# Re-timing of the side jobs hosted under the first two tiles of layer 1

A Trainium2 kernel in raw Bass, reviewed for correctness before it was run.

## The reference

~~~python
import jax, jax.numpy as jnp
from jax import lax
import numpy as np
D_MODEL = 1024
BATCH = 1
SEQ = 512
DEPTH = 2
GRID_W = 64
CTX_LEN = 256
HEAD_DIM = 64
A_HEADS = 8
A_KV_HEADS = 2
C_HEADS = 8
C_KV_HEADS = 2
WINDOW = 128
BLOCK = 128
BRANCH_WIDTH = A_HEADS * HEAD_DIM
B_WIDTH = BRANCH_WIDTH
CONV_W = 3
N_BRANCH = 3
N_MOD = 6
ROPE_THETA = 10000.0
PEER_HEADS = 8
N_KEYS = 128
N_EXPERTS = N_KEYS * N_KEYS
PEER_TOPK = 16
PEER_QDIM = 256
PEER_BLOCK = 128
IN_COLS = (A_HEADS + 2 * A_KV_HEADS + C_HEADS + 2 * C_KV_HEADS) * HEAD_DIM + 3 * B_WIDTH + N_BRANCH * D_MODEL
DEEPNORM_ALPHA = (2 * DEPTH) ** 0.25
DEEPNORM_BETA = (8 * DEPTH) ** -0.25
LN_EPS = 1e-6
RMS_EPS = 1e-6
NEG_INF = -1e30
ATTN_SCALE = HEAD_DIM ** -0.5
kernel_name = 'hybrid_dit_gqa_conv_swa_peer'
def _in_splits():
    sizes = (A_HEADS * HEAD_DIM, A_KV_HEADS * HEAD_DIM, A_KV_HEADS * HEAD_DIM,
             C_HEADS * HEAD_DIM, C_KV_HEADS * HEAD_DIM, C_KV_HEADS * HEAD_DIM,
             B_WIDTH, B_WIDTH, B_WIDTH, N_BRANCH * D_MODEL)
    return [int(v) for v in np.cumsum(sizes)[:-1]]
def layer_norm(x, g, b):
    xf = x.astype(jnp.float32)
    mu = jnp.mean(xf, axis=-1, keepdims=True)
    xc = xf - mu
    var = jnp.mean(xc * xc, axis=-1, keepdims=True)
    return (xc * lax.rsqrt(var + LN_EPS) * g + b).astype(x.dtype)
def rms_norm(x, g):
    xf = x.astype(jnp.float32)
    return (xf * lax.rsqrt(jnp.mean(xf * xf, axis=-1, keepdims=True) + RMS_EPS) * g).astype(x.dtype)
def modulate(x, shift, scale):
    return x * (1 + scale) + shift
def axial_rope(n_tok):
    rows = n_tok // GRID_W
    row = jnp.repeat(jnp.arange(rows, dtype=jnp.int32), GRID_W)
    col = jnp.tile(jnp.arange(GRID_W, dtype=jnp.int32), rows)
    quarter = HEAD_DIM // 4
    inv_freq = ROPE_THETA ** (-jnp.arange(quarter, dtype=jnp.float32) / quarter)
    ang = jnp.stack([row, col], axis=-1).astype(jnp.float32)[..., None] * inv_freq
    return jnp.cos(ang), jnp.sin(ang)
def apply_rope(x, cos, sin):
    xr = x.astype(jnp.float32).reshape(*x.shape[:-1], 2, 2, HEAD_DIM // 4)
    x1, x2 = xr[..., 0, :], xr[..., 1, :]
    c = cos[None, :, None]
    s = sin[None, :, None]
    out = jnp.stack([x1 * c - x2 * s, x2 * c + x1 * s], axis=-2)
    return out.reshape(x.shape).astype(x.dtype)
def to_blocks(x):
    b, l = x.shape[:2]
    return jnp.moveaxis(x.reshape(b, l // BLOCK, BLOCK, *x.shape[2:]), 1, 0)
def from_blocks(x):
    nb, b = x.shape[:2]
    return jnp.moveaxis(x, 0, 1).reshape(b, nb * BLOCK, *x.shape[3:])
def dense_gqa(q, k, v, sink_g=None):
    s = jnp.einsum('bqkgd,bskd->bkgqs', q, k).astype(jnp.float32) * ATTN_SCALE
    if sink_g is not None:
        s_sink = jnp.broadcast_to(sink_g.astype(jnp.float32)[None, :, :, None, None], s.shape[:-1] + (1,))
        p = jax.nn.softmax(jnp.concatenate([s, s_sink], axis=-1), axis=-1)[..., :-1]
    else:
        p = jax.nn.softmax(s, axis=-1)
    return jnp.einsum('bkgqs,bskd->bqkgd', p.astype(v.dtype), v)
def banded_attention(q, k, v, k_ctx, v_ctx, sink_g):
    s_len = q.shape[1]
    pad = ((0, 0), (BLOCK, BLOCK), (0, 0), (0, 0))
    def band(t):
        tb = to_blocks(jnp.pad(t, pad))
        return jnp.concatenate([tb[:-2], tb[1:-1], tb[2:]], axis=2)
    valid = jnp.pad(jnp.ones((s_len,), jnp.bool_), (BLOCK, BLOCK)).reshape(-1, BLOCK)
    valid = jnp.concatenate([valid[:-2], valid[1:-1], valid[2:]], axis=1)
    rel = jnp.arange(3 * BLOCK)[None, :] - BLOCK - jnp.arange(BLOCK)[:, None]
    in_win = jnp.abs(rel) <= WINDOW
    n_loc = 3 * BLOCK
    n_ctx = k_ctx.shape[1]
    def blk(args):
        qb, kb, vb, vmask = args
        s_loc = jnp.einsum('bqkgd,bskd->bkgqs', qb, kb).astype(jnp.float32) * ATTN_SCALE
        s_loc = jnp.where(in_win & vmask[None, :], s_loc, NEG_INF)
        s_ctx = jnp.einsum('bqkgd,bskd->bkgqs', qb, k_ctx).astype(jnp.float32) * ATTN_SCALE
        s_sink = jnp.broadcast_to(sink_g.astype(jnp.float32)[None, :, :, None, None], s_ctx.shape[:-1] + (1,))
        p = jax.nn.softmax(jnp.concatenate([s_loc, s_ctx, s_sink], axis=-1), axis=-1).astype(vb.dtype)
        return (jnp.einsum('bkgqs,bskd->bqkgd', p[..., :n_loc], vb)
                + jnp.einsum('bkgqs,bskd->bqkgd', p[..., n_loc:n_loc + n_ctx], v_ctx))
    out = lax.map(blk, (to_blocks(q), band(k), band(v), valid))
    return from_blocks(out)
def short_conv(xb, gb, gc, w):
    z = gc * xb
    half = CONV_W // 2
    zp = jnp.pad(z, ((0, 0), (half, half), (0, 0)))
    n = z.shape[1]
    y = sum(w[i] * zp[:, i:i + n] for i in range(CONV_W))
    return gb * y
def merge_branches(ya, yb, yc, gate_logits, w_branch, w_out):
    gates = jax.nn.sigmoid(gate_logits).reshape(*gate_logits.shape[:-1], N_BRANCH, D_MODEL)
    m = sum(gates[..., i, :] * (y @ w_branch[i]) for i, y in enumerate((ya, yb, yc)))
    return m @ w_out
def token_mixer(h_lat, h_ctx, w_in, q_g, k_g, conv_w, sink, w_branch, w_out, cos, sin, need_ctx):
    bsz, s_len, _ = h_lat.shape
    c_len = h_ctx.shape[1]
    g_a = A_HEADS // A_KV_HEADS
    g_c = C_HEADS // C_KV_HEADS
    splits = _in_splits()
    def heads(t, n):
        return t.reshape(*t.shape[:-1], n, HEAD_DIM)
    qa, ka, va, qc, kc, vc, xb, gb, gc, glog = jnp.split(h_lat @ w_in, splits, axis=-1)
    qa_x, ka_x, va_x, qc_x, kc_x, vc_x, xb_x, gb_x, gc_x, glog_x = jnp.split(h_ctx @ w_in, splits, axis=-1)
    qa = apply_rope(rms_norm(heads(qa, A_HEADS), q_g), cos, sin).reshape(bsz, s_len, A_KV_HEADS, g_a, HEAD_DIM)
    ka = apply_rope(rms_norm(heads(ka, A_KV_HEADS), k_g), cos, sin)
    va = heads(va, A_KV_HEADS)
    ka_x = rms_norm(heads(ka_x, A_KV_HEADS), k_g)
    va_x = heads(va_x, A_KV_HEADS)
    k_all = jnp.concatenate([ka_x, ka], axis=1)
    v_all = jnp.concatenate([va_x, va], axis=1)
    ya = from_blocks(lax.map(lambda qb: dense_gqa(qb, k_all, v_all), to_blocks(qa)))
    ya = ya.reshape(bsz, s_len, A_HEADS * HEAD_DIM)
    sink_g = sink.reshape(C_KV_HEADS, g_c)
    qc = apply_rope(heads(qc, C_HEADS), cos, sin).reshape(bsz, s_len, C_KV_HEADS, g_c, HEAD_DIM)
    kc = apply_rope(heads(kc, C_KV_HEADS), cos, sin)
    vc = heads(vc, C_KV_HEADS)
    kc_x = heads(kc_x, C_KV_HEADS)
    vc_x = heads(vc_x, C_KV_HEADS)
    yc = banded_attention(qc, kc, vc, kc_x, vc_x, sink_g).reshape(bsz, s_len, C_HEADS * HEAD_DIM)
    yb = short_conv(xb, gb, gc, conv_w)
    y_lat = merge_branches(ya, yb, yc, glog, w_branch, w_out)
    if need_ctx:
        qa_x = rms_norm(heads(qa_x, A_HEADS), q_g).reshape(bsz, c_len, A_KV_HEADS, g_a, HEAD_DIM)
        ya_x = dense_gqa(qa_x, ka_x, va_x).reshape(bsz, c_len, A_HEADS * HEAD_DIM)
        qc_x = heads(qc_x, C_HEADS).reshape(bsz, c_len, C_KV_HEADS, g_c, HEAD_DIM)
        yc_x = dense_gqa(qc_x, kc_x, vc_x, sink_g).reshape(bsz, c_len, C_HEADS * HEAD_DIM)
        yb_x = short_conv(xb_x, gb_x, gc_x, conv_w)
        y_ctx = merge_branches(ya_x, yb_x, yc_x, glog_x, w_branch, w_out)
    else:
        y_ctx = None
    return y_lat, y_ctx
def peer(h, w_pq, sub_keys, u_tab, v_tab):
    shape = h.shape
    blocks = h.reshape(-1, PEER_BLOCK, D_MODEL)
    half = PEER_QDIM // 2
    def blk(xb):
        q = (xb @ w_pq).reshape(PEER_BLOCK, PEER_HEADS, 2, half)
        s = jnp.einsum('thpd,hpnd->thpn', q, sub_keys).astype(jnp.float32)
        s1, i1 = lax.top_k(s[:, :, 0], PEER_TOPK)
        s2, i2 = lax.top_k(s[:, :, 1], PEER_TOPK)
        cand = (s1[..., :, None] + s2[..., None, :]).reshape(PEER_BLOCK, PEER_HEADS, PEER_TOPK * PEER_TOPK)
        cand_idx = (i1[..., :, None] * N_KEYS + i2[..., None, :]).reshape(PEER_BLOCK, PEER_HEADS, PEER_TOPK * PEER_TOPK)
        top, pos = lax.top_k(cand, PEER_TOPK)
        expert = jnp.take_along_axis(cand_idx, pos, axis=-1)
        g = jax.nn.softmax(top, axis=-1).astype(xb.dtype)
        u = jnp.take(u_tab, expert, axis=0)
        v = jnp.take(v_tab, expert, axis=0)
        a = jax.nn.gelu(jnp.einsum('td,thkd->thk', xb, u), approximate=False) * g
        return jnp.einsum('thk,thkd->td', a, v)
    return lax.map(blk, blocks).reshape(shape)
def setup_inputs(seed: int = 0) -> dict:
    key = jax.random.key(seed)
    ks = jax.random.split(key, 21)
    L = DEPTH
    D = D_MODEL
    def nrm(k, shape, scale):
        return jax.random.normal(k, shape, jnp.float32) * scale
    return {
        'x': nrm(ks[0], (BATCH, SEQ, D), 1.0),
        'c': nrm(ks[1], (BATCH, D), 1.0),
        'ctx': nrm(ks[2], (BATCH, CTX_LEN, D), 1.0),
        'c_ctx': nrm(ks[3], (D,), 1.0),
        'w_mod': nrm(ks[4], (L, D, N_MOD * D), 0.5 * D ** -0.5),
        'b_mod': nrm(ks[5], (L, N_MOD * D), 0.02),
        'w_in': nrm(ks[6], (L, D, IN_COLS), D ** -0.5),
        'q_norm': 1.0 + nrm(ks[7], (L, HEAD_DIM), 0.02),
        'k_norm': 1.0 + nrm(ks[8], (L, HEAD_DIM), 0.02),
        'conv_w': nrm(ks[9], (L, CONV_W, B_WIDTH), CONV_W ** -0.5),
        'sink': nrm(ks[10], (L, C_HEADS), 0.5),
        'w_branch': nrm(ks[11], (L, N_BRANCH, BRANCH_WIDTH, D), DEEPNORM_BETA * BRANCH_WIDTH ** -0.5),
        'w_out': nrm(ks[12], (L, D, D), DEEPNORM_BETA * D ** -0.5),
        'ln1_g': 1.0 + nrm(ks[13], (L, D), 0.02),
        'ln1_b': nrm(ks[14], (L, D), 0.02),
        'w_pq': nrm(ks[15], (L, D, PEER_HEADS * PEER_QDIM), D ** -0.5),
        'sub_keys': nrm(ks[16], (L, PEER_HEADS, 2, N_KEYS, PEER_QDIM // 2), (PEER_QDIM // 2) ** -0.5),
        'u_tab': nrm(ks[17], (L, N_EXPERTS, D), D ** -0.5),
        'v_tab': nrm(ks[18], (L, N_EXPERTS, D), DEEPNORM_BETA * PEER_HEADS ** -0.5),
        'ln2_g': 1.0 + nrm(ks[19], (L, D), 0.02),
        'ln2_b': nrm(ks[20], (L, D), 0.02),
    }
def reference(x, c, ctx, c_ctx, w_mod, b_mod, w_in, q_norm, k_norm, conv_w, sink, w_branch, w_out,
              ln1_g, ln1_b, w_pq, sub_keys, u_tab, v_tab, ln2_g, ln2_b):
    s_len = x.shape[1]
    cos, sin = axial_rope(s_len)
    alpha = DEEPNORM_ALPHA
    for layer in range(DEPTH):
        need_ctx = layer < DEPTH - 1
        mod = (jax.nn.silu(c) @ w_mod[layer] + b_mod[layer])[:, None, :]
        mod_x = jax.nn.silu(c_ctx) @ w_mod[layer] + b_mod[layer]
        sh1, sc1, g1, sh2, sc2, g2 = jnp.split(mod, N_MOD, axis=-1)
        xsh1, xsc1, xg1, xsh2, xsc2, xg2 = jnp.split(mod_x, N_MOD, axis=-1)
        y, y_x = token_mixer(modulate(x, sh1, sc1), modulate(ctx, xsh1, xsc1), w_in[layer],
                             q_norm[layer], k_norm[layer], conv_w[layer], sink[layer],
                             w_branch[layer], w_out[layer], cos, sin, need_ctx)
        x = layer_norm(alpha * x + g1 * y, ln1_g[layer], ln1_b[layer])
        f = peer(modulate(x, sh2, sc2), w_pq[layer], sub_keys[layer], u_tab[layer], v_tab[layer])
        x = layer_norm(alpha * x + g2 * f, ln2_g[layer], ln2_b[layer])
        if need_ctx:
            ctx = layer_norm(alpha * ctx + xg1 * y_x, ln1_g[layer], ln1_b[layer])
            f_x = peer(modulate(ctx, xsh2, xsc2), w_pq[layer], sub_keys[layer], u_tab[layer], v_tab[layer])
            ctx = layer_norm(alpha * ctx + xg2 * f_x, ln2_g[layer], ln2_b[layer])
    return x
_drawn_inputs = setup_inputs
def setup_inputs(seed=0):
    import zlib
    import numpy as np
    out = dict(_drawn_inputs(seed))
    spreads = {}
    factors = {'ctx': 8.0, 'c_ctx': 7.128, 'b_mod': 7.952, 'q_norm': 8.0, 'k_norm': 8.0, 'sink': 64.0}
    for name, (base, spread) in spreads.items():
        noise = np.random.default_rng([zlib.crc32(name.encode()), seed]).standard_normal(out[name].shape)
        drawn = base * np.exp(spread * noise) if base else spread * noise
        out[name] = __import__('jax').numpy.asarray(drawn.astype(out[name].dtype))
    for name, factor in factors.items():
        out[name] = (out[name] * factor).astype(out[name].dtype)
    return out
~~~

## The kernel before

This version passed the check below.

Parts that the change does not touch are left out, as marked.

~~~python
from contextlib import ExitStack
import concourse.bass as bass
from concourse import mybir
P = 128
D = 1024
KD = D // P
LAYERS = 2
LAT, CTX = 4, 2
TILES = LAT + CTX
TOK = TILES * P
HD = 64
HEADS = 8
KV = 2
BW = HEADS * HD
BC = BW // P
SCALE = HD ** -0.5
ALPHA = (2 * LAYERS) ** 0.25
EPS = 1e-6
NEG = -1e30
LOWEST = -3.4e38
PH = 8
TOPK = 16
NK = 128
EXPERTS = NK * NK
PAIR = 2 * TOPK
UR, VR = 6, 8
NS = 3
LEAD = 3
LAG = 2
BEHIND = 36
EARLY = 12
ORDER = [(0, 4), (0, 5), (0, 0), (0, 1), (0, 2), (0, 3), (1, 0), (1, 1), (1, 2), (1, 3)]
FIRST = (0, TILES)
COUNT = (TILES, LAT)
KEYS = [(0, (4, 5)), (0, (2, 3)), (0, (0, 1)), (1, (4, 5)), (1, (0, 1)), (1, (2,)), (1, (3,))]
LATE = 6
FOLDED = (0, 6)
QUERIES = [(0, 4, False), (0, 0, False), (0, 2, True), (1, 0, False), (1, 2, True)]
CONVS = [(0, 4, 2, 256, 0), (0, 0, 2, 258, 0), (0, 2, 0, 258, 2), (1, 0, 2, 258, 0), (1, 2, 0, 258, 2)]
EDGES = {("xt", 1, 0): 1, ("xt", 2, 1): 2, ("qx", 2): 3, ("xt", 4, 1): 4, ("xt", 5, 0): 5, ("qx", 4): 6}
EDGES_FOR_CONV = (0, 1, 3, 5, 6)
BRANCHES = (1, 2, 0)
GROUP_CHUNKS = ((0, 1, 2, 3, 4, 5), (0, 1, 2, 3, 4, 5), (0, 1, 2, 3)) * 2 + ((4, 5), (4, 5))
OPENING = (0, 3, 2, 5, 1, 4)
SPLIT = 6
SH1, SC1, G1, SH2, SC2, G2 = range(6)
MODS = 12
BY_PRODUCT = (0, 1, 2, 3) + tuple(range(MODS + 4, 2 * MODS))
BLOCKS = [(0, b) for b in range(16, 48)] + [(1, b) for b in range(16)]
GROUPS_BY_DOT = len(BLOCKS) // 4
ASKED_TOGETHER = ((4, 5), (8, 9))
ENDED_TOGETHER = ((4, 5), (8, 9))
TEAMS = ((0,), (1,), (2, 3), (4, 5), (6, 7), (8, 9))
F32 = mybir.dt.float32
U32 = mybir.dt.uint32
ALU = mybir.AluOpType
ACT = mybir.ActivationFunctionType
AX = mybir.AxisListType.X
T_G1, T_L1G, T_L1B, T_G2, T_L2G, T_L2B, NROWS = 0, 2, 3, 4, 6, 7, 8
E_G2, E_L2G, E_L2B = range(3)
ROWS = ((E_G2, T_G2 + 1, 0), (E_L2G, T_L2G, 0), (E_L2B, T_L2B, 0), (E_G2, T_G2, 0),
        (E_G2, T_G2, 1), (E_L2G, T_L2G, 1), (E_L2B, T_L2B, 1))
def rows_for_end(n):
    return 3 if n < 2 else 4 if n < 6 else 7
def asks(n):
    return all(n != second for _, second in ASKED_TOGETHER)
def asked_with(n):
    return next((second for first, second in ASKED_TOGETHER if first == n), None)
def queries_asked(j):
    return sum(PH for n in range(j // PH) if asks(n)) + (j % PH if asks(j // PH) else 0)
def ended_with(m):
    return next((pair for pair in ENDED_TOGETHER if m in pair), (m,))
def team_of(m):
    g = next(g for g, tiles in enumerate(TEAMS) if m in tiles)
    return g, TEAMS[g].index(m)
def keys_job(j):
    tiles = KEYS[j][1]
    return ([[("xt", j, i)] for i in range(len(tiles))] + [[("kvp", j, part)] for part in range(4)] + [[("kvv", j)]]
            + [[("kvr", j, i)] for i in range(len(tiles))] + [[("kvt", j)]])
def queries_job(j):
    return ([[("qx", j)]] + [[("qp", j, 0, part)] for part in range(4)] + [[("qs", j), ("qp", j, 1, 0)]]
            + [[("qr", j, 0, 0), ("qp", j, 1, 1)], [("qr", j, 0, 1), ("qp", j, 1, 2)], [("qp", j, 1, 3)], [("qt", j, 0)]]
            + [[("qr", j, 1, 0)], [("qr", j, 1, 1)], [("qt", j, 1)]])
def conv_job(j):
    return [[("cv", j, st)] for st in range(16)]
def attention(pairs):
    out = [[] for _ in range(4 * len(pairs) + 3)]
    for i, (m, q) in enumerate(pairs):
        out[4 * i].append(("sc", m, q))
        for off, kind in ((0, "va"), (2, "yc")):
            if i:
                out[4 * i + off].append((kind,) + pairs[i - 1])
        for off, kind in ((1, "mx"), (2, "ex"), (3, "rs"), (3, "tp"), (3, "ev")):
            out[4 * i + off].append((kind, m, q))
    out[-3].append(("va",) + pairs[-1])
    out[-1].append(("yc",) + pairs[-1])
    return out
def near_part(*tiles):
    return attention([(m, q) for m in tiles for q in range(4)])
def attention_alone(m):
    order = ("sc4 sc5 mx4 ex4 mx5 rs4 tp4 ev4 ex5 sc6 rs5 tp5 ev5 va4 mx6 yc4 sc7 ex6 va5 mx7 yc5 rs6 tp6 ev6 ex7 "
             "va6 rs7 yc6 tp7 ev7 va7 yc7").split()
    return [[(s[:2], m, int(s[2:]))] for s in order]
def merge_first(g):
    out = []
    tiles = TEAMS[g]
    for e in range(6):
        for part in GROUP_CHUNKS[e]:
            out.append([("gp", g, e, part)])
            if e % 3 and part == 1:
                out[-1] += [("ml", m, e - 1) for m in tiles]
            if part == 4:
                out[-1] += [("sg", m, e) for m in tiles]
        if e % 3 == 2:
            out[-1] += [("sg", m, e) for m in tiles]
    return out
def merge_opening():
    out = []
    for at, e in enumerate(OPENING):
        for part in GROUP_CHUNKS[e]:
            out.append([("gp", 0, e, part)])
            if at and OPENING[at - 1] % 3 < 2 and part == 1:
                out[-1].append(("ml", 0, OPENING[at - 1]))
            if part == 4:
                out[-1].append(("sg", 0, e))
        if e % 3 == 2:
            out[-1].append(("sg", 0, e))
    return out + [[("ml", 0, OPENING[-1])]]
def merge_last(m):
    out = [[("ga", m, 0, 0)], [("ga", m, 0, 1)], [("ga", m, 1, 0), ("mk", m, 0)], [("ga", m, 1, 1)],
           [("mt", m, 0), ("mk", m, 1)], [("wo", m, 0)], [("wo", m, 1)], [("mt", m, 1), ("wo", m, 2)]]
    out += [[("wo", m, 3)], [("wo", m, 4)], [("rw", m, 0), ("wo", m, 5)], [("wo", m, 6)], [("rc", m), ("wo", m, 7)]]
    return out + [[("on", m, 0)], [("rw", m, 1), ("on", m, 1)]] + [[("on", m, st)] for st in range(2, 7)]
def merge_last_of_two(a, b):
    out = [[("ga", a, 0, 0)], [("ga", a, 0, 1)], [("ga", a, 1, 0), ("mk", a, 0), ("mk", b, 0)], [("ga", a, 1, 1)],
           [("mt", a, 0), ("mt", b, 0), ("mk", a, 1), ("mk", b, 1)], [("mt", a, 1), ("mt", b, 1)], [("rw", a, 0)], [("rc", a)]]
    out += [[("wo", a, k)] for k in range(KD)]
    out += [[("on", b, 0), ("on", a, 0)], [("rw", a, 1), ("on", a, 1)]] + [[("on", a, st)] for st in range(2, 7)]
    return out + [[("on", b, st)] for st in range(1, 7)]
def opening():
    out = [[("xp", 0, 0)], [("xp", 0, 1)]] + modulations(range(4)) + [[("xt", 0, 0)], [("xt", 0, 1)]]
    cv = iter(conv_job(0))
    keys, asked = keys_job(0), queries_job(0)
    def conv(*beside):
        return next(cv) + list(beside)
    out += keys[2:6]
    out += [conv(("kvv", 0)), conv(("kvr", 0, 0)), conv(("kvr", 0, 1)), conv(), conv(), [("kvt", 0)]]
    out += asked[1:5] + [[("qs", 0), ("qp", 0, 1, 0)], [("qr", 0, 0, 0), ("qp", 0, 1, 1)], [("qr", 0, 0, 1), ("qp", 0, 1, 2)],
                         [("qp", 0, 1, 3)]]
    out += [conv(), [("qt", 0, 0)], conv(("qr", 0, 1, 0)), conv(("qr", 0, 1, 1)), [("qt", 0, 1)]] + list(cv)
    beside = merge_opening()
    near = attention([(0, q) for q in range(8)])
    for i in range(max(len(near), len(beside))):
        if i < len(beside):
            out.append(beside[i])
        if i < len(near):
            out.append(near[i])
    out += merge_last(0)
    long = [g for g in out if any(d[0] in ("kvp", "cv", "qp", "gp", "wo") for d in g)]
    for i in range(len(BLOCKS)):
        long[1 + i * (len(long) - 9) // len(BLOCKS)].append(("md", i))
    last = next(i for i, g in enumerate(out) if ("md", 31) in g)
    out[last].append(("tab", 0))
    return out
def modulations(which):
    which = list(which)
    return ([[("mod", b, 0)] + ([("mod", which[i - 1], 1)] if i else []) for i, b in enumerate(which)]
            + [[("mod", which[-1], 1)]])
def plan():
    out = []
    def alone(groups):
        for g in groups:
            out.append((None, list(g)))
    def spread_over(at, groups, lo, hi):
        for i, g in enumerate(groups):
            at.setdefault(lo + i * (hi - lo) // len(groups), []).extend(g)
    def lead(n):
        l = ORDER[n][0]
        alone([[("turn", n)]])
        for jj, st in ((0, 0), (0, 1), (0, 2), (1, 0), (0, 3), (1, 1), (1, 2), (0, 4), (2, 0), (1, 3), (2, 1), (2, 2), (1, 4)):
            alone([[("lead", l, jj, st)]])
            if (jj, st) == (0, 2):
                alone([[("hn", n)]])
    def ending(*tiles):
        far = attention([(m, q) for m in tiles for q in range(4, 8)])
        return far + (merge_last(*tiles) if len(tiles) == 1 else merge_last_of_two(*tiles))
    alone(opening())
    lead(0)
    def hosted(n):
        at = {}
        def put(groups, lo, hi):
            spread_over(at, groups, lo, hi)
        if n == 0:
            put(near_part(1) + merge_first(1) + ending(1), 0, 62)
            put(keys_job(1), 62, 74)
            put([[("turn", 1)], [("row", 0)], [("row", 1)], [("row", 2)]], 74, 78)
            put(keys_job(2) + queries_job(1) + conv_job(1), 78, 126)
        elif n == 1:
            put(near_part(2, 3) + merge_first(2) + ending(2), 0, 84)
            put([[("turn", 2)]], 84, 85)
            put(ending(3), 86, 126)
        elif n == 2:
            put(queries_job(2)[0:1], 0, 1)
            put(queries_job(2)[1:] + conv_job(2), 10, 40)
            put(near_part(4, 5), 44, 78)
            put([[("turn", 3)], [("row", 3)]], 78, 80)
            put(merge_first(3), 82, 126)
        elif n == 3:
            put(ending(4, 5), 0, 66)
            put(keys_job(3), 66, 82)
            put([[("turn", 4)], [("turn", 5)]], 82, 85)
            put(modulations(BY_PRODUCT[4:]), 84, 126)
        elif n == 4:
            put(keys_job(4) + queries_job(3), 46, 80)
            put(near_part(6), 90, 126)
        elif n == 5:
            put([[("tab", 1)]], 20, 21)
            put(keys_job(5) + conv_job(3), 42, 66)
            put(near_part(7) + merge_first(4), 70, 128)
        elif n == 6:
            put([[("nk", 0)]], 0, 1)
            put(ending(7), 1, 26)
            put(queries_job(4)[0:1], 26, 27)
            put(queries_job(4)[1:] + conv_job(4), 33, 68)
            put([[("turn", 7)], [("row", 4)], [("row", 5)], [("row", 6)]], 74, 78)
            put(near_part(8, 9) + merge_first(5)[0:16], 79, 126)
        elif n == 7:
            put(merge_first(5)[16:], 0, 28)
            put(ending(8, 9), 28, 82)
            put([[("turn", 8)], [("turn", 9)]], 82, 85)
        if n + 1 < FIRST[ORDER[n][0]] + COUNT[ORDER[n][0]]:
            put([[("hn", n + 1)]], 127, 128)
        return at
    for l in range(LAYERS):
        for S in range(P * COUNT[l] + BEHIND + 8):
            n = FIRST[l] + S // P
            at = hosted(n) if S % P == 0 and S // P < COUNT[l] else at if S % P else {}
            out.append(((l, S), at.get(S % P, [])))
        if l == 0:
            alone(keys_job(LATE) + attention_alone(SPLIT) + merge_last(SPLIT))
            lead(SPLIT)
    return out
ENDS = {"kvt": "kv", "on": "out", "turn": "turn", "hn": "hn", "row": "row", "tab": "tab", "sg": "sg", "ml": "ml", "mt": "mt",
        "ev": "ev", "yc": "yc", "mod": "mod", "qt": "q", "cv": "cv", "nk": "nk"}
LAST = {"on": 6, "mod": 1, "qt": 1, "cv": 15}
def stages_before(steps):
    count = dict.fromkeys(ENDS.values(), 0)
    out = {}
    for _, beside in steps:
        for d in beside:
            out[d] = dict(count)
            if d[0] in ENDS and (d[0] not in LAST or d[2] == LAST[d[0]]):
                count[ENDS[d[0]]] += 1
    return out
def number_among(steps):
    count, out = {}, {}
    for _, beside in steps:
        for d in beside:
            count[d[0]] = out[d] = count.get(d[0], 0) + 1
    return out
def chunk_counts(steps):
    used, n = {}, 0
    for at, beside in steps:
        if at:
            l, S = at
            i, k = divmod(S, TOPK)
            j = PH * FIRST[l] + i
            if k in (8, 9) and i + LEAD < PH * COUNT[l] and asks((j + LEAD) // PH):
                n += 1
                used["q", j + LEAD, k - 8] = n
        for d in beside:
            if d[0] == "mod" and d[2] == 0:
                n += 4
            elif d[0] in ("kvp", "qp", "gp", "ga", "wo") or d[0] == "cv" and d[2] % 4 < 3:
                n += 1
            elif d[0] == "lead" and d[3] == 0:
                n += 2
                used["q", PH * FIRST[d[1]] + d[2], 1] = n
            used[d] = n
    return used
def chunk_order(steps):
    out = []
    for at, beside in steps:
        if at:
            l, S = at
            i, k = divmod(S, TOPK)
            j = PH * FIRST[l] + i
            if k in (8, 9) and i + LEAD < PH * COUNT[l] and asks((j + LEAD) // PH):
                out.append(("q", j + LEAD, k - 8))
        for d in beside:
            if d[0] == "mod" and d[2] == 0:
                out += [("mod", d[1], part) for part in range(4)]
            elif d[0] in ("kvp", "qp", "gp", "ga", "wo"):
                out.append(d)
            elif d[0] == "cv" and d[2] % 4 < 3:
                out.append(("cv", d[1], 3 * (d[2] // 4) + d[2] % 4))
            elif d[0] == "lead" and d[3] == 0:
                out += [("q", PH * FIRST[d[1]] + d[2], part) for part in range(2)]
    return out
def couples(order):
    place, last = [], []
    opened = {}
    for n, d in enumerate(order):
        couple = d[:-1] + (d[-1] // 2,)
        if d[-1] % 2 == 0:
            opened[couple] = len(last)
            last.append(n)
        u = opened[couple]
        last[u] = n
        place.append((u, d[-1] % 2))
    return place, [n + 1 for n in last]
def slots():
    m_at, u_at, v_at, users = {}, {}, {}, {}
    turns = {"u": 0, "v": 0}
    def take(ring, size, who):
        slot = (ring, turns[ring] % size)
        turns[ring] += 1
        earlier = users.setdefault(slot, [])
        earlier.append(who)
        return slot + (len(earlier), earlier[-2] if len(earlier) > 1 else None)
    for i in range(len(BLOCKS)):
        m_at[i] = take("v", VR, ("block_dots", 2 * i + 2))
    for l in range(LAYERS):
        r0, n = P * FIRST[l], P * COUNT[l]
        for S in range(n + BEHIND):
            if S < n:
                u_at[r0 + S] = take("u", UR, ("dots_done", r0 + S + 1))
            if S >= BEHIND:
                row = r0 + S - BEHIND
                ring = "u" if S >= n and (S - n) % (UR + VR) >= VR else "v"
                v_at[row] = take(ring, UR if ring == "u" else VR, ("v_used", row + 1))
    return m_at, u_at, v_at
class Chain:
    def __init__(self, eng, sem):
        self.eng, self.sem, self.k = eng, sem, 0
    def inc(self, ins):
        ins.then_inc(self.sem, 1)
        self.k += 1
    def wait(self):
        self.eng.wait_ge(self.sem, self.k)
class Waits:
    def __init__(self, eng, sems):
        self.eng, self.sems, self.seen = eng, sems, {}
    def wait_ge(self, name, n):
        if n > self.seen.get(name, 0):
            self.eng.wait_ge(self.sems[name], n)
            self.seen[name] = n
def hybrid_dit_peer(nc, x, ctx, cc, c_rows, w_mod, w_modt, b_mod, w_qkv, q_norm, k_norm, conv_w, sink, w_conv, w_gb,
                    w_out, ln, w_pq, sub_keys, u_tab, v_tab, rope_c, rope_s, out):
    with ExitStack() as stack:
        def sb(name, shape, dt=F32):
            return stack.enter_context(nc.sbuf_tensor(name, shape, dt))
        def sem(name):
            return stack.enter_context(nc.semaphore(name))
        x_all = sb("x_all", [P, TILES, D])
        rows = sb("rows", [P, 3, D])
        cols = sb("cols", [P, LAYERS, KD, NROWS])
        wring = sb("wring", [P, NS, 2 * D])
        keys = sb("keys", [P, 2 * PH, P])
        ur = sb("ur", [P, UR, D])
        vr = sb("vr", [P, VR, D])
        hn = sb("hn", [P, D])
        hT = sb("hT", [P, KD, 2, P])
        spread = sb("spread", [P, 2, PAIR, 32])
        kT = sb("kT", [P, 2, TOK])
        vals = sb("vals", [P, 2, TILES, P])
        ident = sb("ident", [P, P])
        iota16 = sb("iota16", [P, TOPK])
        pick_mask = sb("pick_mask", [P, 8, 32])
        tri = sb("tri", [P, 2, P])
        ropec = sb("ropec", [P, LAT, HD])
        ropes = sb("ropes", [P, LAT, HD])
        qn = sb("qn", [P, LAYERS, HD])
        kn = sb("kn", [P, LAYERS, HD])
        sinks = sb("sinks", [P, LAYERS, HEADS])
        nsink = sb("nsink", [P, LAYERS, HEADS])
        convw = sb("convw", [P, LAYERS, BC, 3])
        ccol = sb("ccol", [P, KD, 2])
        csig = sb("csig", [P, KD, 2])
        csilu = sb("csilu", [P, KD, 32])
        bias_t = sb("bias_t", [P, LAYERS, 48])
        mod_t = sb("mod_t", [P, LAYERS, 48, 2])
        ln_t = sb("ln_t", [P, 4 * LAYERS, KD])
        msb = sb("msb", [P, 2, P])
        kss = sb("kss", [P, 2, KV])
        qss = sb("qss", [P, 2, HEADS])
        mx = sb("mx", [P, 2, 2, 2])
        nm = sb("nm", [P, 2, 2])
        sums = sb("sums", [P, 2, 3, 2])
        total = sb("total", [P, 2, 2])
        rec = sb("rec", [P, 2, 2])
        fold = sb("fold", [P, 3, 2, KD])
        stats = sb("stats", [P, 2, 2, 6])
        mv = sb("mv", [P, 2, 2])
        sd_m = sb("sd_m", [P, 3])
        sd_e = sb("sd_e", [P, 3])
        q_kept = x_all[:, LAT:TILES, :].rearrange("p t (h q) -> p (t h) q", q=2 * P)
        qT_sb = sb("qT_sb", [P, 2, P])
        sc = [sb(f"sc{b}", [P, 2, P]) for b in range(2)]
        work = sb("work", [P, 2, TOPK * TOPK])
        cand = work[:, 0, :].rearrange("p (a b) -> p a b", b=TOPK)
        cand2 = work[:, 1, :].rearrange("p (a b) -> p a b", b=TOPK)
        sc2 = work[:, 1, :].rearrange("p (a b) -> p a b", b=P)
        eq = work[:].rearrange("p t (a b) -> p (t a) b", b=TOPK)
        gates = sb("gates", [P, PH * TOPK])
        v16 = sb("v16", [P, 2, TOPK])
        i16 = sb("i16", [P, 2, TOPK], U32)
        i16f = sb("i16f", [P, 2, TOPK])
        top = sb("top", [P, TOPK])
        pos = sb("pos", [P, TOPK], U32)
        ab = sb("ab", [P, 2, TOPK], U32)
        abf = sb("abf", [P, 2, TOPK])
        sel = sb("sel", [P, 2, TOPK])
        ntop = sb("ntop", [P, 1])
        te = sb("te", [P, TOPK])
        tsum = sb("tsum", [P, 2])
        idx = sb("idx", [P, PH * TOPK], U32)
        idxf = sb("idxf", [P, 2, PAIR])
        idxT = sb("idxT", [P, 3, PAIR], U32)
        dots = sb("dots", [P, 2, TOPK])
        gl = sb("gl", [P, TOPK])
        coef = sb("coef", [P, 2, PAIR])
        q_all = sb("q_all", [P, 2, 2, BC, P])
        edges = sb("edges", [P, KD, 2])
        AK = 36.25
        arena = sb("arena", [P, int(AK * 256)])
        def region(kb, *shape):
            n = 1
            for v in shape:
# ... lines 430 to 506 left out
        ps = stack.enter_context(nc.psum_tensor("ps", [P, 8 * BW], F32))
# ... lines 508 to 513 left out
        xts = nc.dram_tensor("xts", [LAYERS, TILES, P, KD, P], F32).ap()
# ... lines 515 to 529 left out
        PLAN = plan()
        M_AT, U_AT, V_AT = slots()
# ... lines 532 to 534 left out
        USED = chunk_counts(PLAN)
        CHUNKS, COUPLE_READ = couples(chunk_order(PLAN))
        DONE = number_among(PLAN)
        BEFORE = stages_before(PLAN)
        READ = {m: n + 1 for n, m in enumerate(d[1] for _, beside in PLAN for d in beside if d[0] == "on" and d[2] == 0)}
        XT_BEFORE = [sum(len(tiles) for _, tiles in KEYS[:j]) for j in range(len(KEYS) + 1)]
# ... lines 541 to 746 left out
        def _(pe):
# ... lines 748 to 756 left out
            def mm(o, lhsT, rhs, first=True, last=True):
                return nc.tensor.matmul(o, lhsT, rhs, start=first, stop=last, skip_group_check=True)
            def turn(o, src):
                return nc.tensor.transpose(o, src, ident[:])
            def free_banks(d):
# ... lines 762 to 765 left out
                w.wait_ge("x_mid", c["out"])
                w.wait_ge("hT_done", c["turn"])
                w.wait_ge("hn_done", c["hn"])
                w.wait_ge("mod_done", c["mod"])
# ... lines 770 to 776 left out
            def mod(b, st):
# ... lines 778 to 793 left out
                else:
                    w.wait_ge("mod_copied", n + 1)
                    w.wait_ge("mod_done", n - 1)
                    turn(bank(base + 2 + e % 2, 0, P), msb[:, e % 2, :]).then_inc(s["mod_tr"], 1)
            def to_all(b, l, r):
                w.wait_ge("cols_done", l + 1)
# ... lines 800 to 816 left out
            def turned(j, i):
# ... lines 818 to 830 left out
                for k in range(KD):
                    m = turn(bank(b + k // 4, k % 4 * P, (k % 4 + 1) * P), x_all[:, tiles[i], k * P:(k + 1) * P])
                m.then_inc(s["tx_mm"], 1)
            late = []
# ... lines 835 to 850 left out
            def turn_near_keys():
                free_banks(("nk", 0))
                w.wait_ge("nk_roped", 1)
                turn(bank(4, 0, P), near_k).then_inc(s["nk_mm"], 1)
            def keys_product(j, part):
                if j == LATE:
# ... lines 857 to 866 left out
            def turn_keys(j):
                w.wait_ge("rk_done", XT_BEFORE[j + 1])
                w.wait_ge("v_copied", j + 1)
                if j == LATE:
                    turn(bank(4, 0, P), rkl[:, 0:P]).then_inc(s["tk_mm"], 1)
                    return
                for i in range(len(KEYS[j][1])):
                    for br in range(2):
                        m = turn(bank(4, (2 * br + i) * P, (2 * br + i + 1) * P), rk[:, i, br * P:(br + 1) * P])
                m.then_inc(s["tk_mm"], 1)
            def queries_product(j, br, part):
# ... lines 878 to 888 left out
            def turn_queries(j, br):
                w.wait_ge("rqc_done" if br else "rqa_done", 2 * j + 2)
                for i in range(2):
                    for k in range(BC):
                        m = turn(bank(4 + 2 * br + i, k * P, (k + 1) * P), rq[:, i, k * P:(k + 1) * P])
                m.then_inc(s["tqc_mm" if br else "tqa_mm"], 1)
            def conv(j, st):
# ... lines 896 to 949 left out
            def turn_p(m, q):
# ... lines 951 to 955 left out
                for half in range(2):
                    w.wait_ge("p_done", 3 * a + half + 1)
                    for b in range(len(near)):
                        k = turn(bank(b0 + 2 * half, b * P, (b + 1) * P), p_[:, half, b * P:(b + 1) * P])
                k.then_inc(s["pt_mm"], 1)
                w.wait_ge("p_done", 3 * a + 3)
                for half in range(2):
                    for b in range(len(far)):
                        o = (len(near) + b) * P
                        k = turn(bank(b0 + 1, (2 * half + b) * P, (2 * half + b + 1) * P), p_[:, half, o:o + P])
                if far:
                    k.then_inc(s["pt_mm"], 1)
# ... lines 968 to 1026 left out
            def turn_m(m, hf):
                w.wait_ge("m_done", DONE["mk", m, hf])
                for k in range(4):
                    x_ = turn(bank(turned_bank(m, hf), k * P, (k + 1) * P), gate_sums(m)[:, (4 * hf + k) * P:(4 * hf + k + 1) * P])
                x_.then_inc(s["mt_mm"], 1)
            def project_out(m, k):
# ... lines 1033 to 1045 left out
            def turn_h(n):
                t = ORDER[n][1]
                if n not in FOLDED:
                    free_banks(("turn", n))
                if n in FOLDED:
                    w.wait_ge("x_hat", FOLDED.index(n) + 1)
# ... lines 1052 to 1054 left out
                for k in range(KD):
                    m = turn(bank(4 + k // 4, k % 4 * P, (k % 4 + 1) * P), x_all[:, t, k * P:(k + 1) * P])
                m.then_inc(s["ht_mm"], 1)
            def turn_back(n):
# ... lines 1059 to 1061 left out
                for k in range(KD):
                    m = turn(bank(4 + k // 4, k % 4 * P, (k % 4 + 1) * P), hT[:, k, int(not asks(n)), :])
                m.then_inc(s["hn_mm"], 1)
            def query(j, part):
# ... lines 1066 to 1136 left out
            for at, steps in PLAN:
                if at:
                    peer(*at)
                for d in steps:
# ... lines 1141 to 1173 left out
                    elif kind == "wo":
                        project_out(*job)
                    elif kind == "turn":
                        turn_h(*job)
                    elif kind == "hn":
# ... lines 1179 to 1187 left out
        def _(act):
# ... lines 1189 to 1428 left out
            for at, steps in PLAN:
                if at:
                    peer(*at)
                for d in steps:
# ... lines 1433 to 1463 left out
                    elif kind == "on" and job[1] == 3:
                        out_root(job[0])
                    elif kind == "turn":
                        copy_hT(*job)
                    elif kind == "lead":
# ... lines 1469 to 2015 left out
def _rope_tables():
# ... lines 2017 to 2019 left out
    col = np.tile(np.arange(64), LAT * P // 64)
# ... lines 2021 to 2027 left out
def kernel(x, c, ctx, c_ctx, w_mod, b_mod, w_in, q_norm, k_norm, conv_w, sink, w_branch, w_out, ln1_g, ln1_b,
# ... lines 2029 to 2035 left out
    L = LAYERS
# ... lines 2037 to 2068 left out
    for n, v in a.items():
        arrays[f"in_{n}"] = np.ascontiguousarray(v)
        aps[n] = nc.dram_tensor(f"in_{n}", v.shape, mybir.dt.from_np(v.dtype), kind="ExternalInput").ap()
    out = nc.dram_tensor("out_0", (1, LAT * P, D), F32, kind="ExternalOutput").ap()
# ... lines 2073 to 2076 left out
~~~

## The change

The change re-spaces the work hosted beside the expert loop for tiles 6 and 7, so that the side jobs sit more evenly under the row traffic. The ending of tile 7 moves to steps 28 to 56, and its transposition into `hT` follows directly. Query job 4, convolution 4, the broadcast rows and the near attention of tiles 8 and 9 come after that. Six more chunks of the last merge move from host 6 into host 7, and the waits are recomputed from the new plan.

~~~diff
--- before.py
+++ after.py
@@ -218,16 +218,17 @@
             put(keys_job(5) + conv_job(3), 42, 66)
             put(near_part(7) + merge_first(4), 70, 128)
         elif n == 6:
             put([[("nk", 0)]], 0, 1)
-            put(ending(7), 1, 26)
-            put(queries_job(4)[0:1], 26, 27)
-            put(queries_job(4)[1:] + conv_job(4), 33, 68)
-            put([[("turn", 7)], [("row", 4)], [("row", 5)], [("row", 6)]], 74, 78)
-            put(near_part(8, 9) + merge_first(5)[0:16], 79, 126)
+            put(ending(7), 28, 56)
+            put([[("turn", 7)]], 56, 57)
+            put(queries_job(4)[0:1], 57, 58)
+            put(queries_job(4)[1:] + conv_job(4), 62, 94)
+            put([[("row", 4)], [("row", 5)], [("row", 6)]], 94, 97)
+            put(near_part(8, 9) + merge_first(5)[0:10], 97, 126)
         elif n == 7:
-            put(merge_first(5)[16:], 0, 28)
-            put(ending(8, 9), 28, 82)
+            put(merge_first(5)[10:], 0, 32)
+            put(ending(8, 9), 32, 82)
             put([[("turn", 8)], [("turn", 9)]], 82, 85)
         if n + 1 < FIRST[ORDER[n][0]] + COUNT[ORDER[n][0]]:
             put([[("hn", n + 1)]], 127, 128)
         return at
~~~

## The check

The check is the build for the chip, then a run in the instruction-level simulator with its race detector on. The run must end, and the outputs must be finite and agree with the reference within bounds. The ways it can end:

A. it passes
B. a data race: two accesses to the same memory (SBUF, PSUM or DRAM) that nothing orders, a PSUM bank conflict among them
C. a semaphore race: a wait that different increments can meet, or an increment or clear that is not ordered with a wait and can change what the wait sees
D. deadlock or hang: instructions wait on each other for ever, whether the build finds the cycle, the simulator stops, or the run times out
E. NaN or inf turns up in an output or on the way
F. wrong values: finite, but they differ from the reference by more than the check allows
G. a read of memory that was never written or still holds another tile's data, or an access out of bounds
H. the build refuses the kernel: no space, an operand or instruction that the hardware rules do not allow, or a check of the builder such as low-precision accumulation
I. the chip stops the program with an error

## The review, before the run

Most counts come from the plan (`USED`, `DONE`, `BEFORE`), so a move renumbers them. What remains at risk is a constraint carried only by where a job was placed.

**`hT`, least trusted.** `turn_back` reads `hT[:, k, int(not asks(n)), :]`. Only tiles 5 and 9 do not ask, so tiles 6 and 7 both use slot 0. PE reads it for the queries, and ACT writes it in `copy_hT`.

`chunk_order` places query `j + LEAD` at `k in (8, 9)` of step `S = 16*i + k`, with `j = 48 + i` in layer 1. `lead(6)` asks heads 0 to 2 of tile 6. The rest fall as follows:
- head 3 at 8 and 9
- head 4 at 24 and 25
- head 5 at 40 and 41
- head 6 at 56 and 57
- head 7 at 72 and 73

Tile 7's first query is at 88 and 89. Slot 0 may therefore change hands only between 73 and 88.

The old plan put `("turn", 7)` at 74. Every other hosted turn that replaces slot 0 stands at 74 or later: 74, 84, 78, 82, 82. The new line `put([[("turn", 7)]], 56, 57)` puts it at 56. `peer(*at)` runs before the step's jobs, so part 0 of head 6 precedes the turn. Part 1 at 57 and both parts of head 7 follow it.

The outcome depends on `copy_hT`, which is not shown:
- **It waits for tile 6's query products.** ACT stops at 56 for a product that PE issues at 73. PE reaches `("qx", 4)` at 57, where the bank-release waits include `w.wait_ge("hT_done", c["turn"])`. That count is now 8, including turn 7. PE waits for ACT and ACT for PE, so the run hangs.
- **It waits only for `ht_mm`.** PE order protected the old placement, since the Trainium skill's TensorE page says matmuls complete in program order. Now ACT's write and PE's read at 57 have no visible order, which is a race. Even if something orders them, tile 6 takes head 7 from tile 7's activations and its values are wrong.

No branch is healthy. An explicit release is the natural guard for a buffer written by another engine, so the hang is slightly more likely.

**Banks 4 and 5 at step 127.** `merge_first(5)[0:16]` ended after branch step 2 with its `sg` jobs, a clean boundary. `[0:10]` ends after parts 0 to 3 of step 1. Its `sg` comes with part 4, now in host 7. `("hn", 7)` at 127 transposes into `bank(4 + k // 4, ...)`. The `sg` count known there excludes step 1, so `free_banks` cannot protect those gate logits. If the gate banks are 4 and 5, they are overwritten. This comes later than the `hT` conflict.

**Checked and found safe.**
- `ending(7)` has 39 groups over 28 steps. The last lands at 55, so `x_mid` precedes turn 7 in the plan.
- `nk`, `ending(7)`, `qx` 4 and convolution 4 keep their relative order, so the fixed `EDGES` numbers still match.
- `near_part(8, 9)` has 35 groups. With ten merge groups the last lands at 125, before `hn`.
- Host 7 gets 22 merge groups in steps 0 to 31, then 64 ending groups before the turns at 82 and 83. Tiles 8 and 9 are asked from 88.
- Rows 4 to 6 at 94 to 96 still precede tile 6's end, which is past step 128 + 36. Layer 0 has finished with the old rows.
- Weight couples stay paired, because ten is an even split and query parts stay adjacent. Interleaving opens at most two couples against `NS = 3`.
- Shapes, dtypes and allocations are untouched, and no read of unwritten memory appears.

Chances: A 4, B 32, C 2, D 45, E 1, F 13, G 1, H 1, I 1.

Forecast: D

## The result

The version deadlocked.

~~~text
DeadlockException: Deadlock detected!
simulate(): machine quiescent with 13 timeline(s) still parked — deadlock:
  core 0 I-19812: parked on SemWait { wait: SyncWait { sync_type: semaphore, id: 178, ant_name: Some("qT_copied"), wait_mode: sem_ge_imm, wait_value: Some(47), wait_reg: None }, receive_overhead_ns: 12 }
  core 0 I-24840: parked on SemWait { wait: SyncWait { sync_type: semaphore, id: 126, ant_name: Some("w_used"), wait_mode: sem_ge_imm, wait_value: Some(504), wait_reg: None }, receive_overhead_ns: 4 }
  core 0 I-32456: parked on SemWait { wait: SyncWait { sync_type: semaphore, id: 182, ant_name: Some("exp_done"), wait_mode: sem_ge_imm, wait_value: Some(54), wait_reg: None }, receive_overhead_ns: 7 }
  core 0 I-32458: parked on DeviceAcquire { device: Engine { engine: DVE, component: WAIT_STAGE }, role: OTHER, parts: DeviceParts { mask: 65535, mode: 0 } }
  core 0 I-32460: parked on DeviceAcquire { device: Engine { engine: DVE, component: WAIT_STAGE }, role: OTHER, parts: DeviceParts { mask: 65535, mode: 0 } }
  core 0 I-32462: parked on DeviceAcquire { device: Engine { engine: DVE, component: WAIT_STAGE }, role: OTHER, parts: DeviceParts { mask: 65535, mode: 0 } }
  core 0 I-32463: parked on DeviceAcquire { device: Engine { engine: DVE, component: WAIT_STAGE }, role: OTHER, parts: DeviceParts { mask: 65535, mode: 0 } }
  core 0 I-32465: parked on DeviceAcquire { device: Engine { engine: DVE, component: WAIT_STAGE }, role: OTHER, parts: DeviceParts { mask: 65535, mode: 0 } }
  core 0 I-32467: parked on DeviceAcquire { device: Engine { engine: DVE, component: WAIT_STAGE }, role: OTHER, parts: DeviceParts { mask: 65535, mode: 0 } }
  core 0 I-36500: parked on DeviceAcquire { device: Engine { engine: DVE, component: WAIT_STAGE }, role: OTHER, parts: DeviceParts { mask: 65535, mode: 0 } }
  core 0 I-36501: parked on DeviceAcquire { device: Engine { engine: DVE, component: WAIT_STAGE }, role: OTHER, parts: DeviceParts { mask: 65535, mode: 0 } }
  core 0 I-573: parked on SemWait { wait: SyncWait { sync_type: semaphore, id: 126, ant_name: Some("w_used"), wait_mode: sem_ge_imm, wait_value: Some(496), wait_reg: None }, receive_overhead_ns: 0 }
  core 0 I-7409: parked on SemWait { wait: SyncWait { sync_type: semaphore, id: 192, ant_name: Some("v_used"), wait_mode: sem_ge_imm, wait_value: Some(793), wait_reg: None }, receive_overhead_ns: 8 }
  Core 0: PE waits for ACT, ACT waits for PE.
[cut]
~~~

## The repair

A later version passed the same check. Against the failing version:

~~~diff
--- before.py
+++ after.py
@@ -213,27 +213,27 @@
         elif n == 4:
             put(keys_job(4) + queries_job(3), 46, 80)
             put(near_part(6), 90, 126)
         elif n == 5:
             put([[("tab", 1)]], 20, 21)
             put(keys_job(5) + conv_job(3), 42, 66)
             put(near_part(7) + merge_first(4), 70, 128)
         elif n == 6:
             put([[("nk", 0)]], 0, 1)
-            put(ending(7), 28, 56)
-            put([[("turn", 7)]], 56, 57)
-            put(queries_job(4)[0:1], 57, 58)
-            put(queries_job(4)[1:] + conv_job(4), 62, 94)
-            put([[("row", 4)], [("row", 5)], [("row", 6)]], 94, 97)
-            put(near_part(8, 9) + merge_first(5)[0:10], 97, 126)
+            put(ending(7), 26, 54)
+            put(queries_job(4)[0:1], 54, 55)
+            put(queries_job(4)[1:], 59, 74)
+            put([[("turn", 7)], [("row", 4)], [("row", 5)], [("row", 6)]], 74, 78)
+            put(conv_job(4), 78, 96)
+            put(near_part(8, 9), 96, 126)
         elif n == 7:
-            put(merge_first(5)[10:], 0, 32)
-            put(ending(8, 9), 32, 82)
+            put(merge_first(5), 0, 38)
+            put(ending(8, 9), 38, 82)
             put([[("turn", 8)], [("turn", 9)]], 82, 85)
         if n + 1 < FIRST[ORDER[n][0]] + COUNT[ORDER[n][0]]:
             put([[("hn", n + 1)]], 127, 128)
         return at
     for l in range(LAYERS):
         for S in range(P * COUNT[l] + BEHIND + 8):
             n = FIRST[l] + S // P
             at = hosted(n) if S % P == 0 and S // P < COUNT[l] else at if S % P else {}
             out.append(((l, S), at.get(S % P, [])))
~~~

## Why

The fault is `put([[("turn", 7)]], 56, 57)` in host 6. It places the hand-over of `hT` slot 0 to tile 7 before tile 6 has issued its last queries.

**Which product 504 is.** The chunks can be counted with `chunk_counts`.

- `opening()` makes 84: 16 for `mod`, 4 for `kvp`, 12 for `cv`, 8 for `qp`, 32 for `gp`, and 12 for `ga` and `wo`.
- `lead(0)` adds 6.
- The layer 0 queries add 74: 37 heads of two parts, since tile 5 does not ask.
- Hosts 0 to 5 add 72, 56, 52, 48, 12 and 48.
- The late keys and `merge_last(SPLIT)` add 16.
- `lead(6)` adds 6, which gives 474.

In the failing host 6:

| Step | Chunks | Count reached |
|---|---|---|
| 8, 9, 24, 25, 40, 41 | heads 3 to 5 of tile 6 | 480 |
| 41 to 50 | `ga` and `wo` of tile 7 | 492 |
| 56, 57 | head 6 | 494 |
| 62 to 70 | `qp` of query job 4 | 502 |
| 72, 73 | head 7 | 504 |

So, at one increment per chunk (the incrementing lines are left out), `w_used` reaches 504 only with part 1 of head 7, tile 6's last query product. The parked wait on `w_used` 504 fits the release of `hT` slot 0 inside `copy_hT(7)`. That function is left out above, so this rests on the exact match of the number.

**The cycle.** In ACT's program the job `("turn", 7)` stands at step 56, ahead of all ACT work of step 57 and later. PE finishes head 6 at step 57, and head 7's products stand later, at steps 72 and 73. Between them PE needs the copy of head 6's query. 40 heads asked in layer 0 plus seven of tile 6 give 47, the value of the parked wait on `qT_copied`.

ACT would make that copy after step 56, but it stands at the 504 wait. PE would reach 504 after the copy, but it stands at the 47 wait. The tool says the same: "PE waits for ACT, ACT waits for PE."

The other `w_used` wait, 496, agrees. With `NS = 3`, couple 501/502 needs couple 495/496 read. The earlier threshold, 494, had therefore been met, and PE had stopped between 494 and 496. The wait on `exp_done`, listed beside the parked DVE instructions, and the wait on `v_used` are consistent with the two stopped engines; the lines that raise these two semaphores are left out.

**The repair.** The line that cures it is `put([[("turn", 7)], [("row", 4)], [("row", 5)], [("row", 6)]], 74, 78)`. The turn is back at step 74, after head 7 at 72 and 73 and before tile 7's first query at 88. The count for head 7 part 1 is still 504, because the same chunks precede it, but now the wait follows work that ACT itself must serve. This is a cure: the order is right and no wait was dropped.

The moves of `ending(7)`, the query job, `conv_job(4)` and the near attention do not touch this cycle. Placing the whole of `merge_first(5)` in host 7 removes a cut inside branch step 1. No run shows whether that cut was a fault. No run with only the turn moved back to 74 is shown.

**Not settled.** The tool does not label every parked instruction with its engine. The step at which PE waits for `qT_copied` is in left-out lines.

## On a chip

On a chip this would hang as well, because each engine stands in its own instruction stream at a semaphore wait that only the other can satisfy. This rests on the counts above and on the Trainium skill's "Debugging Trainium Hangs", which names an unsatisfiable set of semaphore waits as a usual cause; no chip run is shown.

## The review in hindsight

The forecast D was right, and for the right placement. The deciding step was the window: "Slot 0 may therefore change hands only between 73 and 88", set against the turn at 56. ACT waiting for tile 6's products, the review's first branch, is what the parked 504 points to.

One detail was wrong. The review closed the cycle on PE's side at `("qx", 4)`, through `w.wait_ge("hT_done", c["turn"])`. PE was in fact parked on `qT_copied` 47, the copy of tile 6's own head 6. That the `qx` job calls `free_banks` was assumed from lines not printed. The review had all the plan code needed to count the chunks, and doing so would have given 504 as the threshold to expect in `copy_hT` if it waits for tile 6's products.

The B share of 32 came from the hidden wait in `copy_hT`, which the printed lines could not settle. The cut of `merge_first(5)` at ten groups remains a suspicion that no run tested.

## What to carry to other kernels

When jobs are moved in a static plan, derive for each shared buffer the window between its last old read and its first new read, and check that the hand-over stays inside it. Recomputed semaphore values do not protect the move: a wait placed earlier can name a count that is reached only later, by an engine that still needs the waiter. Counting the increments up to that value shows which step the wait really stands for.
